# A change to a kernel

A Trainium2 kernel in raw Bass. Each change is traced through the code before it is run; then its result is given, and at the end why.

## The inputs

From the reference program:

~~~python
D_MODEL = 1024
BATCH = 1
SEQ = 256
DEPTH = 2
N_MIXERS = 2
N_RWKV_LAYERS = (DEPTH + N_MIXERS - 1) // N_MIXERS
N_DIFF_LAYERS = DEPTH // N_MIXERS
NORM_EPS = 1e-6
RW_HEAD = 64
RW_HEADS = D_MODEL // RW_HEAD
RW_WIDTH = RW_HEADS * RW_HEAD
RW_N_PROJ = 4
RW_N_MIX = 6
DECAY_LORA = max(32, int(round(1.8 * D_MODEL ** 0.5 / 32)) * 32)
ICLR_LORA = max(32, int(round(1.8 * D_MODEL ** 0.5 / 32)) * 32)
GN_EPS = 64e-5
DA_HEADS = 8
DA_QK_DIM = D_MODEL // DA_HEADS // 2
DA_V_DIM = 2 * DA_QK_DIM
DA_WIDTH = DA_HEADS * DA_V_DIM
DA_SUBLN_EPS = 1e-5
ROPE_THETA = 10000.0
Q_BLOCK = 128
PLE_DIM = 256
N_A_LAYERS = DEPTH // 2
N_B_LAYERS = DEPTH - N_A_LAYERS
D_FF = 2816
FFN_HALF = 0.5
SSM_EXPAND = 2
SSM_D_INNER = SSM_EXPAND * D_MODEL
SSM_HEAD_DIM = 64
SSM_HEADS = SSM_D_INNER // SSM_HEAD_DIM
SSM_GROUPS = 4
SSM_STATE = 128
SSM_CONV = 4
SSM_CHUNK = 256
SSM_CONV_DIM = SSM_D_INNER + 2 * SSM_GROUPS * SSM_STATE
SSM_IN_DIM = SSM_D_INNER + SSM_CONV_DIM + SSM_HEADS
def setup_inputs(seed=0):
    out = dict(first_inputs(seed))
    for name, value in second_inputs(seed + 1).items():
        if name != "x":
            out[name + "_2"] = value
    return out
def setup_inputs(seed=0):
    import zlib
    import numpy as np
    out = dict(_drawn_inputs(seed))
    spreads = {}
    factors = {'rw_w1': 8.0,
     'rw_w2': 8.0,
     'rw_k_k': 2.859,
     'rw_ln_b': 4.516,
     'da_lq1': 5.737,
     'da_lk1': 8.0,
     'da_lq2': 4.596,
     'da_lk2': 7.792,
     'pe_norm': 3.29,
     'ssm_conv_b_2': 5.06,
     'kv_norm_2': 5.269,
     'k_norm_2': 8.0,
     'attn_norm_2': 8.0,
     'q_norm_2': 8.0,
     'sinks_2': 36.324}
    for name, (base, spread) in spreads.items():
        noise = np.random.default_rng([zlib.crc32(name.encode()), seed]).standard_normal(out[name].shape)
        drawn = base * np.exp(spread * noise) if base else spread * noise
        out[name] = __import__('jax').numpy.asarray(drawn.astype(out[name].dtype))
    for name, factor in factors.items():
        out[name] = (out[name] * factor).astype(out[name].dtype)
    return out
~~~

## The kernel

This version passes the check below. Parts that the changes do not touch are left out, as marked.

~~~python
from contextlib import ExitStack
import math
import numpy as np
import concourse.bass as bass
from concourse import mybir
F32 = mybir.dt.float32
F32R = mybir.dt.float32r
ALU = mybir.AluOpType
ACT = mybir.ActivationFunctionType
X = mybir.AxisListType.X
P = 128
T = 256
TT = T // P
D = 1024
# ... lines 15 to 17 left out
COLS = 512
SLAB_K = 4
BANKS = 8
RAW_SLOTS, PART_SLOTS = 3, 3
# ... lines 22 to 25 left out
SSM_H = 32
CONV_ORDER = (4, 5, 0, 1, 2, 3)
# ... lines 28 to 87 left out
    def step(self, ins):
        ins.then_inc(self.sem, 1)
        self.n += 1
        self.last = (self.sem, self.n)
    def settle(self):
        if self.last:
            self.eng.wait_ge(*self.last)
# ... lines 95 to 275 left out
def program(nc, A, out):
# ... lines 277 to 297 left out
    with ExitStack() as ctx:
# ... lines 299 to 304 left out
        xn = sb("xn", [P, TT, D])
# ... lines 306 to 311 left out
        junk = sb("junk", [P, COLS], mybir.dt.bfloat16)
# ... lines 313 to 318 left out
        minus_half = sb("minus_half", [P, 32])
# ... lines 320 to 360 left out
        bias = sb("bias", [P, 16, T], scope=ff)
# ... lines 362 to 367 left out
        sq_tok = sb("sq_tok", [P, TT, D], scope=sw)
        sq_ch = sb("sq_ch", [P, KD, T], scope=sw)
        s_sc = sb("s_sc", [P, 2, 2, T], scope=sw)
        s_pr = sb("s_pr", [P, 2, TT, 2, T], scope=sw)
        s_at = sb("s_at", [P, 2, 3, P], scope=sw)
        s_sm = sb("s_sm", [P, 16, 8], scope=sw)
        sinks = sb("sinks", [P, 16], scope=sw)
        q_norm = sb("q_norm", [P, 64], scope=sw)
# ... lines 376 to 379 left out
        sw_stat = sb("sw_stat", [P, 2, 32], scope=sw)
# ... lines 381 to 407 left out
        gate = sb("gate", [P, TT, D], scope=da)
        rot = sb("rot", [P, TT, D], scope=da)
        q_ch = sb("q_ch", [P, KD, T], scope=da)
        k_ch = sb("k_ch", [P, KD, T], scope=da)
        expo = sb("expo", [P, 2, 2, T], scope=da)
        att = sb("att", [P, 2, TT, T], scope=da)
        att_ch = sb("att_ch", [P, 2, 3, P], scope=da)
        sm = sb("sm", [P, 8 * TT, 8], scope=da)
        lq = sb("lq", [P, 4, 64], scope=da)
        lam = sb("lam", [P, 6], scope=da)
        subln = sb("subln", [P, P], scope=da)
        da_stat = sb("da_stat", [P, 2, 16], scope=da)
# ... lines 420 to 428 left out
        ld_da, ld_ssm, ld_kv, ld_swa = sem("ld_da"), sem("ld_ssm"), sem("ld_kv"), sem("ld_swa")
# ... lines 430 to 440 left out
        def event(*name):
            key = "_".join(map(str, name))
            if key not in named:
                named[key] = sem(key)
            return named[key]
        def ready(eng, *name):
            eng.wait_ge(psum_ready, jobs[name] + 1)
        def consumed(eng, *name):
            j = jobs[name]
            eng.wait_ge(bank_free[j % BANKS], j // BANKS + 1)
        def B(*name):
            return bank[jobs[name] % BANKS]
# ... lines 453 to 463 left out
        def over(x, n):
            return x.unsqueeze(1).broadcast_to([P, n, x.shape[1]])
# ... lines 466 to 491 left out
        def _(sp):
# ... lines 493 to 511 left out
            def load_extras(s):
# ... lines 513 to 523 left out
                if s == "swa":
                    h_done(sp, stage_before.get(s))
                    sp.dma_start(sinks[:, :], A["sinks_2"][0].partition_broadcast(P)).then_inc(ld_swa, 16)
                    sp.dma_start(q_norm[:, :], A["q_norm_2"][0].partition_broadcast(P)).then_inc(ld_swa, 16)
                if s == "da":
# ... lines 529 to 531 left out
                    sp.dma_start(subln[:, :], A["da_subln"][0].partition_broadcast(P)).then_inc(ld_da, 16)
# ... lines 533 to 557 left out
        def _(pool):
            O = Order(pool, pool_step)
            def power(s, what, dst, src, n):
                pool.wait_ge(event(s, what + "_mean"), 1)
                pool.tensor_tensor(dst, src, minus_half[:, 0:n], ALU.pow).then_inc(event(s, what + "_rstd"), 1)
# ... lines 563 to 568 stand in the diff
                                   minus_half[:, 0:2], ALU.pow).then_inc(event(s, "group_rstd"), 1)
            O.step(pool.memset(minus_half[:, :], -0.5))
            O.settle()
            for s in STAGES:
                power(s, "norm", stat[:, 6:8], stat[:, 4:6], 2)
                if s == "rw":
                    power(s, "kap", hstat[:, 1, :, :].rearrange("p t h -> p (t h)"),
                          hstat[:, 0, :, :].rearrange("p t h -> p (t h)"), 32)
                    for w in range(TT):
                        for gg in range(2):
                            for l in range(7):
                                for g in (2 * gg, 2 * gg + 1):
# ... lines 581 to 589 left out
                                    pool.tensor_tensor(level_a[:, g % 2, :, :], ab[:, g % 2, :, 0, :],
                                                       over(C("levels")[:, l * P:(l + 1) * P], 4), ALU.mult) \
                                        .then_inc(event(s, "level_a"), 1)
                                if w == 1 and l == 3:
                                    for t, b in (((0, 0), (0, 1)), ((1, 0),))[gg]:
# ... lines 595 to 601 stand in the diff
                            consumed(pool, s, "xt", i, j)
                        c = slice(i * COLS, (i + 1) * COLS)
                        h8 = slice(8 * i, 8 * i + 8)
                        if i == 0:
                            pool.wait_ge(event(s, "dta"), TT)
                        pool.tensor_tensor(y_tok[:, :, c].rearrange("p t (h c) -> p t h c", c=64),
                                           xs_tok[:, :, c].rearrange("p t (h c) -> p t h c", c=64),
                                           dts[:, 5, :, h8].unsqueeze(3).broadcast_to([P, TT, 8, 64]),
                                           ALU.mult).then_inc(event(s, "x_dt"), 1)
                        pool.wait_ge(event(s, "x_dt"), i + 1)
                        for t in range(TT):
                            x8 = xs_tok[:, t, c].rearrange("p (h c) -> p h c", c=64)
                            pool.tensor_tensor(x8, x8, per_head_in[:, 2, h8].unsqueeze(2).broadcast_to([P, 8, 64]),
                                               ALU.mult).then_inc(event(s, "x_d"), 1)
                    for v in range(SSM_H // 2):
                        pool.wait_ge(event(s, "y_sum"), v + 1)
                        c = slice(v * P, (v + 1) * P)
# ... lines 619 to 623 left out
                if s == "kv":
                    power(s, "head", sw_stat[:, 1, 0:4], sw_stat[:, 0, 0:4], 4)
                    consumed(pool, s, "bias")
                    pool.dma_start(bias_dram, bias_rows[:, :]).then_inc(ld_bias, 16)
                    pool.wait_ge(ld_bias, 16)
# ... lines 629 to 635 stand in the diff
            split = [0]
            def hi_parts(name, count=99):
                while split[0] < min(gemms[name][1], gemms[name][0] + count):
                    n = split[0]
                    _, _, kn, _, cols, _ = slabs[n]
                    act.wait_ge(slab_loaded[n % RAW_SLOTS], 16 * (n // RAW_SLOTS + 1))
                    if n >= PART_SLOTS:
                        slab_released(act, n - PART_SLOTS)
                    act.activation(w_hi[:, n % PART_SLOTS, 0:kn, 0:cols], raw[:, n % RAW_SLOTS, 0:kn, 0:cols],
                                   ACT.Copy).then_inc(slab_hi, 1)
                    split[0] += 1
            def squares(s):
                h_done(act, stage_before.get(s))
                for b in range(2):
                    for t in range(TT):
                        O.step(act.activation(junk[:, :], h[:, t, b * COLS:(b + 1) * COLS], ACT.Square,
                                              accum_out=stat[:, 2 * b + t:2 * b + t + 1]))
# ... lines 653 to 656 left out
            def rstd(s, t):
                if s not in DEFERRED:
                    return 1.0
                if s not in waited_for:
                    act.wait_ge(event(s, "norm_rstd"), 1)
                    waited_for.add(s)
# ... lines 663 to 681 left out
            def rwkv(s):
# ... lines 683 to 694 left out
                def take(x, b):
                    dst = {"r": rw_r, "k": rw_k, "v": rw_v, "g": rw_gate}[x]
# ... lines 697 to 789 left out
            for s in STAGES:
# ... lines 791 to 808 left out
                elif s == "da":
# ... lines 810 to 812 left out
                    dst = [q_tok, q_tok, k_tok, k_tok, v_tok, v_tok, gate, gate]
                    for i in range(8):
                        if i < 7:
                            hi_parts((s, i + 1))
                        if i == 4:
                            act.wait_ge(event(s, "lq_dots"), 1)
                            act.activation(lam[:, 2:4], lam[:, 0:2], ACT.Exp).then_inc(event(s, "lq_exp"), 1)
                        evacuate((s, i), lambda t: dst[i][:, t, (i % 2) * COLS:(i % 2 + 1) * COLS],
# ... lines 821 to 825 left out
                                             ACT.Copy), s, "qk", i)
                    def weigh_values(hd):
                        ready(act, s, "at", hd)
                        frees(act.activation(att_ch[:, hd % 2, :, :],
# ... lines 830 to 835 stand in the diff
                    for hd in range(8):
                        for qt in range(TT):
                            u, n = hd * TT + qt, (qt + 1) * P
                            act.wait_ge(event(s, "max"), u + 1)
                            if u >= 2:
                                act.wait_ge(event(s, "att"), u - 1)
                            for c in range(2):
                                frees(act.activation(expo[:, u % 2, c, 0:n], B(s, "s", hd, qt, c)[:, 0:n], ACT.Exp,
                                                     bias=sm[:, u, 2 + c:3 + c], scale=64 ** -0.5,
# ... lines 845 to 850 stand in the diff
                        if b == 0:
                            activations(s, "dao")
                elif s == "ssm":
                    hi_parts((s, "dt"))
# ... lines 855 to 858 left out
                    hi_parts((s, "z", 0))
# ... lines 860 to 862 left out
                    act.activation(dts[:, 3], dts[:, 2], ACT.Ln, bias=1.0).then_inc(event(s, "dt_log"), 1)
                    for i in range(4):
                        hi_parts((s, "z", i + 1) if i < 3 else (s, "xb", CONV_ORDER[0]))
                        evacuate((s, "z", i), lambda t: z_tok[:, t, i * COLS:(i + 1) * COLS], ACT.Silu)
                    def group_squares(g):
                        act.wait_ge(event(s, "y_gated"), 4 * g + 4)
                        for t in range(TT):
                            act.activation(junk[:, :], y_tok[:, t, g * COLS:(g + 1) * COLS], ACT.Square,
                                           accum_out=ss_stat[:, 0, 2 * g + t:2 * g + t + 1]) \
                                .then_inc(event(s, "group_squares"), 1)
                            act.wait_ge(event(s, "group_squares"), 2 * g + t + 1)
                    def conv_out(i, j):
# ... lines 875 to 877 left out
                        for c in range(2):
                            tile_ = 4 * i + 2 * j + c
                            dst = bc[:, tile_ - 16, :] if i >= 4 else conv_sum[:, n % 2, c, :]
                            act.activation(dst, conv_sum[:, n % 2, c, :], ACT.Silu,
                                           bias=conv_b[:, tile_:tile_ + 1]).then_inc(event(s, "conv_out"), 1)
# ... lines 883 to 907 left out
                    for u in range(SSM_H // 2):
# ... lines 909 to 911 left out
                        for lo2, n2, t in ((0, T, 0), (T, P, 1)):
                            ins = act.activation(seg_slot[u % 3][:, 1, lo2:lo2 + n2],
                                                 B(s, "seg", u, 1)[:, t * P:t * P + n2], ACT.Relu,
                                                 bias=dts[:, 4, t, 2 * u + 1:2 * u + 2], scale=-1.0)
# ... lines 916 to 943 left out
                elif s == "swa":
# ... lines 945 to 956 left out
                    def window_values(pr):
                        for par in range(2):
                            ready(act, s, "at", pr, par)
                            frees(act.activation(s_at[:, par, :, :],
                                                 B(s, "at", pr, par)[:, 0:3 * P].rearrange("p (i q) -> p i q", i=3),
                                                 ACT.Copy), s, "at", pr, par)
                        ready(act, s, "o", pr)
                        frees(act.activation(xn[:, :, pr * P:(pr + 1) * P],
                                             B(s, "o", pr)[:, 0:T].rearrange("p (t c) -> p t c", t=TT),
                                             ACT.Copy), s, "o", pr)
                    for pr in range(8):
                        for qt in range(TT):
                            u, n = pr * TT + qt, (qt + 1) * P
                            act.wait_ge(event(s, "max"), u + 1)
                            if pr >= 2:
                                ready(act, s, "at", pr - 2, 1)
                            for c in range(2):
                                act.activation(s_pr[:, pr % 2, qt, c, 0:n], s_sc[:, u % 2, c, 0:n], ACT.Exp,
                                               bias=s_sm[:, u, 2 + c:3 + c],
                                               accum_out=s_sm[:, u, 4 + c:5 + c]).then_inc(event(s, "exp"), 1)
# ... lines 977 to 982 stand in the diff
                    hi_parts((s, "out", 1))
                elif s.startswith("ffn"):
                    hi_parts((s, "u", 0))
# ... lines 986 to 991 left out
                    for b, (_, cols) in enumerate(blocks):
                        hi_parts((s, "u", b))
                        hi_parts((s, "v", b))
# ... lines 995 to 1004 left out
        def _(dve):
            O = Order(dve, vec_step)
            split = [0]
            def lo_parts(name, count=99):
                while split[0] < min(gemms[name][1], gemms[name][0] + count):
                    n = split[0]
                    _, _, kn, _, cols, _ = slabs[n]
                    dve.wait_ge(slab_hi, n + 1)
                    hi = w_hi[:, n % PART_SLOTS, 0:kn, 0:cols]
                    dve.tensor_tensor(w_lo[:, n % PART_SLOTS, 0:kn, 0:cols], raw[:, n % RAW_SLOTS, 0:kn, 0:cols],
                                      hi.bitcast(F32), ALU.subtract).then_inc(slab_lo, 1)
                    split[0] += 1
# ... lines 1017 to 1023 left out
            def signal(ins, sem_, value):
                ins.then_inc(sem_, 1)
                O.last = (sem_, value)
            def frees_bank(ins, *name):
                frees(ins, *name)
                O.last = (bank_free[jobs[name] % BANKS], jobs[name] // BANKS + 1)
# ... lines 1030 to 1044 left out
            def rstd(s, t):
                if s not in waited_for:
                    dve.wait_ge(event(s, "norm_rstd"), 1)
                    waited_for.add(s)
# ... lines 1049 to 1077 left out
            def add_to_h(name, c0, scale=1.0):
                cols = gemms[name][2]
                for t in range(TT):
                    ready(dve, name, t)
                    dst = h[:, t, c0:c0 + cols]
                    frees_bank(dve.scalar_tensor_tensor(out=dst, in0=B(name, t)[:, 0:cols], scalar=scale, in1=dst,
                                                        op0=ALU.mult, op1=ALU.add), name, t)
            def rwkv(s):
# ... lines 1086 to 1094 left out
                def mix(dst, m, sem_, value):
                    for k in range(KD):
                        ins = dve.scalar_tensor_tensor(out=dst[:, k, :], in0=dx_ch[:, k, :], scalar=mu[:, m, k:k + 1],
# ... lines 1098 to 1100 left out
                    signal(ins, sem_, value)
# ... lines 1102 to 1129 left out
                def per_head(x):
                    return x.rearrange("p t h -> p (t h)").unsqueeze(2).broadcast_to(heads32)
# ... lines 1132 to 1248 left out
            for s in STAGES:
# ... lines 1250 to 1272 left out
                elif s == "da":
# ... lines 1274 to 1286 left out
                    O.step(dve.tensor_scalar(lam[:, 5:6], lam[:, 4:5], -1.0, -LAMBDA_INIT, ALU.mult, ALU.add))
                    for i, x in enumerate((q_tok, k_tok)):
                        for b in range(2):
                            consumed(dve, (s, 2 * i + b), TT - 1)
                        for t in range(TT):
                            xv = x[:, t, :].rearrange("p (g c) -> p g c", c=64)
                            rv = rot[:, t, :].rearrange("p (g c) -> p g c", c=64)
                            cos = C("cos")[:, t * 64:(t + 1) * 64].unsqueeze(1).broadcast_to([P, 16, 64])
                            sin = C("sin")[:, t * 64:(t + 1) * 64].unsqueeze(1).broadcast_to([P, 16, 64])
                            O.step(dve.tensor_tensor(rv[:, :, 0:32], xv[:, :, 32:64], sin[:, :, 0:32], ALU.mult))
                            O.step(dve.tensor_tensor(rv[:, :, 32:64], xv[:, :, 0:32], sin[:, :, 32:64], ALU.mult))
                            O.settle()
                            O.step(dve.tensor_tensor(xv, xv, cos, ALU.mult))
                            O.settle()
                            signal(dve.tensor_tensor(x[:, t, :], x[:, t, :], rot[:, t, :], ALU.add),
# ... lines 1302 to 1348 stand in the diff
                    for b in range(2):
                        add_to_h((s, "out", b), b * COLS)
                        gain_next(s, b)
                elif s == "ssm":
                    norm(s, xn, "scaled")
                    lo_parts((s, "dt"))
                    activations(s)
                    signal(dve.memset(conv_in[:, :, :, 0:3], 0.0), event(s, "padded"), 1)
                    raw_, nabs, ex, lg, one_, dt, dta, nacum = (dts[:, i] for i in range(8))
                    dve.wait_ge(ld_ssm, 16 * 5)
                    for t in range(TT):
                        ready(dve, (s, "dt"), t)
                        frees_bank(dve.tensor_tensor(raw_[:, t, :], B((s, "dt"), t)[:, 0:SSM_H],
                                                     per_head_in[:, 0, :], ALU.add), (s, "dt"), t)
# ... lines 1363 to 1390 left out
                    sums = B(s, "acum")[:, 0:TT * SSM_H].rearrange("p (t h) -> p t h", t=TT)
# ... lines 1392 to 1396 left out
                    for n, i in enumerate(CONV_ORDER):
                        if n < 5:
                            lo_parts((s, "xb", CONV_ORDER[n + 1]), PART_SLOTS)
                        for j in range(2):
                            consumed(dve, (s, "xb", i), j)
                            m = 2 * n + j
                            if m >= 2:
                                dve.wait_ge(event(s, "conv_out"), 2 * (m - 1))
                                prev = CONV_ORDER[n - 1]
                                if prev < 4:
                                    ready(dve, s, "xt", prev, j)
                            for k in range(4):
                                if k:
                                    O.settle()
                                for c in range(2):
                                    tile_ = 4 * i + 2 * j + c
                                    src, dst = conv_in[:, j, c, k:k + T], conv_sum[:, j, c, :]
                                    w_ = conv_w[:, tile_, k:k + 1]
                                    if k == 0:
                                        ins = dve.tensor_scalar(dst, src, w_, None, ALU.mult)
                                    else:
                                        ins = dve.scalar_tensor_tensor(out=dst, in0=src, scalar=w_, in1=dst,
                                                                       op0=ALU.mult, op1=ALU.add)
# ... lines 1420 to 1427 stand in the diff
                        frees_bank(dve.tensor_tensor(cb[:, g, T:T + P], B(s, "cb", g)[:, T:T + P],
                                                     C("tri")[:, 0:P], ALU.mult), s, "cb", g)
                    for j in range(2):
                        consumed(dve, s, "xt", 3, j)
                    def group_mean(g):
                        dve.wait_ge(event(s, "group_squares"), 2 * g + 2)
                        signal(dve.tensor_scalar(ss_stat[:, 0, 2 * g:2 * g + 2], ss_stat[:, 0, 2 * g:2 * g + 2],
                                                 1.0 / COLS, 1e-6, ALU.mult, ALU.add), event(s, "group_mean"), g + 1)
                    def group_scale(g):
# ... lines 1437 to 1439 left out
                        c = slice(g * COLS, (g + 1) * COLS)
                        half = slice(g % 2 * COLS, (g % 2 + 1) * COLS)
# ... lines 1442 to 1449 left out
                    for u in range(SSM_H // 2 + 2):
# ... lines 1451 to 1470 left out
                        if u >= 2:
# ... lines 1472 to 1475 left out
                            ins = dve.tensor_tensor(y_tok[:, :, c], B(s, "y", v)[:, 0:T].rearrange(
# ... lines 1477 to 1492 left out
                elif s == "kv":
# ... lines 1494 to 1496 left out
                    frees_bank(dve.tensor_copy(bias_rows[:, :], B(s, "bias")[0:16, 0:BIAS_N]), s, "bias")
# ... lines 1498 to 1518 left out
                    signal(dve.tensor_scalar(sw_stat[:, 0, 0:4], sw_stat[:, 0, 0:4], 1.0 / 64, 1e-6, ALU.mult,
                                             ALU.add), event(s, "head_mean"), 1)
                    dve.wait_ge(event(s, "head_rstd"), 1)
                    for t in range(TT):
                        for g in range(2):
                            O.step(dve.scalar_tensor_tensor(out=k_tmp[:, t, g, 0, :], in0=k_tmp[:, t, g, 0, :],
                                                            scalar=sw_stat[:, 1, 2 * t + g:2 * t + g + 1],
                                                            in1=k_norm[:, :], op0=ALU.mult, op1=ALU.mult))
                    O.settle()
                    signal(dve.tensor_copy(k_tmp[:, :, :, 1, :].rearrange("p t h c -> p (t h) c"),
                                           k_tmp[:, :, :, 0, :].rearrange("p t h c -> p (t h) c")),
                           event(s, "keys"), 1)
                elif s == "swa":
                    lo_parts((s, "q", 0))
# ... lines 1533 to 1583 stand in the diff
                    for b in range(2):
                        add_to_h((s, "out", b), b * COLS)
                        gain_next(s, b)
                elif s.startswith("ffn"):
# ... lines 1588 to 1621 left out
        def _(pe):
# ... lines 1623 to 1653 left out
            def gemm_by_channel(name, hi, lo_, need):
# ... lines 1655 to 1659 left out
                for j in range(2):
                    o = begin(name, j)
                    for c in range(2):
                        dst = o[:, c * T:(c + 1) * T]
# ... lines 1664 to 1671 left out
            def turn(name, src, k0, nk=2):
                o = begin(*name)
                for k in range(nk):
                    for t in range(TT):
                        c = (k0 + k) * P
                        mm = pe.transpose(o[:, (k * TT + t) * P:(k * TT + t + 1) * P], src[:, t, c:c + P], ident)
                end(mm)
            def turn_activations(s, tag=None, wait=None):
                if wait:
                    wait()
                for i in range(4):
                    if wait is None and i % 2 == 0:
                        pe.wait_ge(event(s, "scaled"), 2 * (i // 2 + 1) if s in DEFERRED else TT)
                    turn((tag or s, "turn", i), xn, 2 * i)
# ... lines 1686 to 1706 left out
            def rwkv(s):
# ... lines 1708 to 1732 left out
                for w in range(TT):
                    for gg in range(2):
# ... lines 1735 to 1806 left out
                        for g in pair:
                            consumed(pe, s, "u", w, g)
                            o = begin(s, "y", w, g)
                            for pp in range(2):
# ... lines 1811 to 1814 left out
                                for par in range(2):
                                    c = 64 * par
                                    dst = o[:, pp * P + c:pp * P + c + 64]
# ... lines 1818 to 1838 left out
            for s in STAGES:
# ... lines 1840 to 1851 left out
                elif s == "da":
# ... lines 1853 to 1859 left out
                    def weigh_values(hd):
                        pe.wait_ge(event(s, "att"), 2 * (hd + 1))
# ... lines 1862 to 1872 left out
                    for hd in range(8):
                        for qt in range(TT):
                            for c in range(2):
                                o = begin(s, "s", hd, qt, c)
                                rows_ = slice(64 * c, 64 * c + 64)
                                pe.matmul(o[:, 0:(qt + 1) * P], q_ch[rows_, hd, qt * P:(qt + 1) * P],
                                          k_ch[rows_, hd, 0:(qt + 1) * P], start=True, stop=False)
                                end(pe.matmul(o[:, qt * P:(qt + 1) * P], ident, C("causal"), start=False, stop=True))
# ... lines 1881 to 1887 stand in the diff
                    turn_activations(s)
                    gemm((s, "dt"), x_hi[0], x_lo[0], turned(s))
                    dta = dts[:, 6]
                    for i in range(4):
# ... lines 1892 to 1898 left out
                    def turn_conv(i):
                        n = CONV_ORDER.index(i)
# ... lines 1901 to 1919 left out
                    for u in range(SSM_H // 2 + 2):
# ... lines 1921 to 1927 left out
                        if u >= 2:
# ... lines 1929 to 1932 left out
                            for c in range(2):
                                x_ = slice((2 * v + c) * 64, (2 * v + c + 1) * 64)
                                w_ = seg_slot[v % 3][:, c, :]
                                pe.matmul(o[:, c * 64:c * 64 + 64], w_[:, 0:P], y_tok[:, 0, x_], start=True, stop=True)
                                dst = o[:, P + c * 64:P + c * 64 + 64]
# ... lines 1938 to 1965 left out
                                           C("flip"), start=True, stop=True)
                    end(mm)
                elif s == "swa":
# ... lines 1969 to 1976 stand in the diff
                    def window_values(pr):
                        pe.wait_ge(event(s, "att"), 4 * (pr + 1))
                        for par in range(2):
                            o = begin(s, "at", pr, par)
                            for i, (qt, kt) in enumerate(((0, 0), (1, 0), (1, 1))):
                                mm = pe.transpose(o[:, i * P:(i + 1) * P],
                                                  s_pr[:, pr % 2, qt, par, kt * P:(kt + 1) * P], ident)
                            end(mm)
                        o = begin(s, "o", pr)
                        for par in range(2):
                            consumed(pe, s, "at", pr, par)
# ... lines 1988 to 2057 left out
~~~

## The check

Each version is built for the chip and then run in the instruction-level simulator with its race detector on. The run must end, and the outputs must be finite and agree with the reference within bounds. A version can fail by a data race, a semaphore race, a deadlock, NaN or inf, wrong values, a read of memory that it has not written, or a refusal by the build. The simulator fills memory that was never written with NaN and refuses most reads of bytes that still belong to an earlier tile. The race detector takes semaphore waits and drains, with what follows from them, as order. Queue order serves between TensorE's matmuls and transposes, except in the row-tile case below; on another engine it does not order a compute instruction's write after an earlier compute instruction's read, whatever the distance. It also counts as data races, when nothing orders them, two engines on one PSUM bank and 32-partition quadrant, reads included; two matmuls from different row tiles of one tiling mode into one bank and quadrant; and two Pool instructions in which different Q7 cores both read or both write the same 16 partitions, the cores being counted from each operand's start partition. A wait on an engine's compute instruction covers its earlier compute instructions. Most reads of SBUF or PSUM bytes last written under another tensor's name are refused, padding included.

## Change 1, to the kernel above

~~~diff
--- before.py
+++ after.py
@@ -563,6 +563,10 @@
             def group_power(s, t, b):
                 h8 = slice(8 * b, 8 * b + 8)
                 power(s, "group%d%d" % (t, b), hstat[:, 1, t, h8], hstat[:, 2, t, h8], 8)
+            def half_power(s, dst, n, b):
+                pool.wait_ge(event(s, "head_mean"), b + 1)
+                pool.tensor_tensor(dst[:, 1, b * n:(b + 1) * n], dst[:, 0, b * n:(b + 1) * n],
+                                   minus_half[:, 0:n], ALU.pow).then_inc(event(s, "head_rstd"), 1)
             def ssm_group_power(s, g):
                 pool.wait_ge(event(s, "group_mean"), g + 1)
                 pool.tensor_tensor(ss_stat[:, 1, 2 * g:2 * g + 2], ss_stat[:, 0, 2 * g:2 * g + 2],
@@ -595,7 +599,15 @@
                                         group_power(s, t, b)
                     group_power(s, 1, 1)
                 if s == "da":
-                    power(s, "head", da_stat[:, 1, :], da_stat[:, 0, :], 16)
+                    for hd in range(8):
+                        consumed(pool, s, "o", hd)
+                        if hd == 0:
+                            pool.wait_ge(event(s, "gate_gained"), 1)
+                        c = slice(hd * P, (hd + 1) * P)
+                        pool.tensor_tensor(xn[:, :, c], xn[:, :, c], gate[:, :, c], ALU.mult) \
+                            .then_inc(event(s, "head_gated"), 1)
+                        if hd in (5, 7):
+                            half_power(s, da_stat, 8, hd // 7)
                 if s == "ssm":
                     for i in range(4):
                         for j in range(2):
@@ -629,7 +641,8 @@
                     pool.dma_start(bias[:, :, :], bass.AP(bias_dram.tensor, 0, [[1, P], [BIAS_N, 16], [1, T]])) \
                         .then_inc(ld_bias, 16)
                 if s == "swa":
-                    power(s, "head", sw_stat[:, 1, :], sw_stat[:, 0, :], 32)
+                    for b in range(2):
+                        half_power(s, sw_stat, 16, b)
         @block.scalar
         def _(act):
             O = Order(act, act_step)
@@ -830,6 +843,11 @@
                                              B(s, "at", hd)[:, 0:3 * P].rearrange("p (i q) -> p i q", i=3),
                                              ACT.Copy), s, "at", hd)
                         ready(act, s, "o", hd)
+                        for t in range(TT):
+                            n = 8 * (hd // 4) + 4 * t + hd % 4
+                            act.activation(junk[:, 0:P], B(s, "o", hd)[:, t * P:(t + 1) * P], ACT.Square,
+                                           accum_out=da_stat[:, 0, n:n + 1]).then_inc(event(s, "head_squares"), 1)
+                            act.wait_ge(event(s, "head_squares"), 2 * hd + t + 1)
                         frees(act.activation(xn[:, :, hd * P:(hd + 1) * P],
                                              B(s, "o", hd)[:, 0:T].rearrange("p (t c) -> p t c", t=TT),
                                              ACT.Copy), s, "o", hd)
@@ -845,6 +863,8 @@
                                                      accum_out=sm[:, u, 4 + c:5 + c]), s, "s", hd, qt, c)
                         if hd:
                             weigh_values(hd - 1)
+                        if hd == 4:
+                            hi_parts((s, "out", 0), PART_SLOTS)
                     weigh_values(7)
                     for b in range(2):
                         hi_parts((s, "out", b))
@@ -977,6 +997,8 @@
                             act.activation(s_sm[:, u, 0:2], s_sm[:, u, 0:2], ACT.Exp).then_inc(event(s, "exp"), 1)
                         if pr:
                             window_values(pr - 1)
+                        if pr == 4:
+                            hi_parts((s, "out", 0), PART_SLOTS)
                     window_values(7)
                     hi_parts((s, "out", 0))
                     activations(s, "swao")
@@ -1302,47 +1324,60 @@
                                    event(s, "roped"), 2 * i + t + 1)
                         lo_parts((s, 5 + i))
                     lo_parts((s, 7))
-                    for u in range(8 * TT):
-                        hd, qt = u // TT, u % TT
-                        n = (qt + 1) * P
-                        for c in range(2):
-                            ready(dve, s, "s", hd, qt, c)
-                            O.step(dve.tensor_reduce(sm[:, u, c:c + 1], B(s, "s", hd, qt, c)[:, 0:n], X, ALU.max))
-                        O.settle()
-                        signal(dve.tensor_scalar(sm[:, u, 2:4], sm[:, u, 0:2], -(64 ** -0.5), None, ALU.mult),
-                               event(s, "max"), u + 1)
-                        for c in range(2):
-                            consumed(dve, s, "s", hd, qt, c)
-                        O.step(dve.reciprocal(sm[:, u, 6:8], sm[:, u, 4:6]))
-                        O.settle()
-                        O.step(dve.tensor_scalar(sm[:, u, 7:8], sm[:, u, 7:8], lam[:, 5:6], None, ALU.mult))
-                        O.settle()
-                        O.step(dve.tensor_scalar(expo[:, u % 2, 1, 0:n], expo[:, u % 2, 1, 0:n], sm[:, u, 7:8],
-                                                 None, ALU.mult))
-                        O.settle()
-                        if hd >= 2 and qt == 0:
-                            ready(dve, s, "at", hd - 2)
-                        signal(dve.scalar_tensor_tensor(out=att[:, hd % 2, qt, 0:n], in0=expo[:, u % 2, 0, 0:n],
-                                                        scalar=sm[:, u, 6:7], in1=expo[:, u % 2, 1, 0:n],
-                                                        op0=ALU.mult, op1=ALU.add), event(s, "att"), u + 1)
-                    consumed(dve, s, "o", 7)
-                    O.step(dve.tensor_tensor(rot[:, :, :], xn[:, :, :], xn[:, :, :], ALU.mult))
-                    O.settle()
-                    heads = rot[:, :, :].rearrange("p t (h c) -> p (t h) c", c=P)
-                    O.step(dve.tensor_reduce(da_stat[:, 0, :], heads, X, ALU.add))
-                    O.settle()
-                    signal(dve.tensor_scalar(da_stat[:, 0, :], da_stat[:, 0, :], 1.0 / P, 1e-5, ALU.mult, ALU.add),
-                           event(s, "head_mean"), 1)
                     consumed(dve, (s, 7), TT - 1)
                     gv = gate[:, :, :].rearrange("p t (h c) -> p (t h) c", c=P)
-                    xv = xn[:, :, :].rearrange("p t (h c) -> p (t h) c", c=P)
-                    O.step(dve.tensor_tensor(gv, gv, subln[:, :].unsqueeze(1).broadcast_to([P, 16, P]), ALU.mult))
                     O.settle()
-                    O.step(dve.tensor_tensor(xn[:, :, :], xn[:, :, :], gate[:, :, :], ALU.mult))
-                    dve.wait_ge(event(s, "head_rstd"), 1)
-                    O.settle()
-                    signal(dve.tensor_tensor(xv, xv, da_stat[:, 1, :].unsqueeze(2).broadcast_to([P, 16, P]),
-                                             ALU.mult), event(s, "heads"), 1)
+                    signal(dve.tensor_tensor(gv, gv, subln[:, :].unsqueeze(1).broadcast_to([P, 16, P]), ALU.mult),
+                           event(s, "gate_gained"), 1)
+                    def heads_mean(b):
+                        dve.wait_ge(event(s, "head_squares"), 8 * (b + 1))
+                        c = slice(8 * b, 8 * b + 8)
+                        signal(dve.tensor_scalar(da_stat[:, 0, c], da_stat[:, 0, c], 1.0 / P, 1e-5, ALU.mult, ALU.add),
+                               event(s, "head_mean"), b + 1)
+                    def heads_scaled(b):
+                        dve.wait_ge(event(s, "head_gated"), 4 * (b + 1))
+                        dve.wait_ge(event(s, "head_rstd"), b + 1)
+                        for t in range(TT):
+                            xv = xn[:, t, b * COLS:(b + 1) * COLS].rearrange("p (h c) -> p h c", c=P)
+                            n = 8 * b + 4 * t
+                            signal(dve.tensor_tensor(xv, xv, da_stat[:, 1, n:n + 4].unsqueeze(2).broadcast_to(
+                                [P, 4, P]), ALU.mult), event(s, "heads"), 2 * b + t + 1)
+                    for u in range(8 * TT + 1):
+                        if u < 8 * TT:
+                            hd, qt = u // TT, u % TT
+                            n = (qt + 1) * P
+                            for c in range(2):
+                                ready(dve, s, "s", hd, qt, c)
+                                O.step(dve.tensor_reduce(sm[:, u, c:c + 1], B(s, "s", hd, qt, c)[:, 0:n], X, ALU.max))
+                            O.settle()
+                            signal(dve.tensor_scalar(sm[:, u, 2:4], sm[:, u, 0:2], -(64 ** -0.5), None, ALU.mult),
+                                   event(s, "max"), u + 1)
+                        if u == 12:
+                            lo_parts((s, "out", 0), PART_SLOTS - 1)
+                        if u == 11:
+                            heads_mean(0)
+                        if u:
+                            v = u - 1
+                            hd, qt = v // TT, v % TT
+                            n = (qt + 1) * P
+                            for c in range(2):
+                                consumed(dve, s, "s", hd, qt, c)
+                            O.step(dve.reciprocal(sm[:, v, 6:8], sm[:, v, 4:6]))
+                            O.settle()
+                            O.step(dve.tensor_scalar(sm[:, v, 7:8], sm[:, v, 7:8], lam[:, 5:6], None, ALU.mult))
+                            O.settle()
+                            O.step(dve.tensor_scalar(expo[:, v % 2, 1, 0:n], expo[:, v % 2, 1, 0:n], sm[:, v, 7:8],
+                                                     None, ALU.mult))
+                            O.settle()
+                            if hd >= 2 and qt == 0:
+                                ready(dve, s, "at", hd - 2)
+                            signal(dve.scalar_tensor_tensor(out=att[:, hd % 2, qt, 0:n], in0=expo[:, v % 2, 0, 0:n],
+                                                            scalar=sm[:, v, 6:7], in1=expo[:, v % 2, 1, 0:n],
+                                                            op0=ALU.mult, op1=ALU.add), event(s, "att"), v + 1)
+                        if u == 15:
+                            heads_scaled(0)
+                    heads_mean(1)
+                    heads_scaled(1)
                     lo_parts((s, "out", 0))
                     activations(s, "dao")
                     lo_parts((s, "out", 1))
@@ -1420,8 +1455,8 @@
                                     if k < 3 or c == 0:
                                         O.step(ins)
                             signal(ins, event(s, "convolved"), m + 1)
-                        if n < 5:
-                            lo_parts((s, "xb", CONV_ORDER[n + 1]))
+                            if n < 5:
+                                lo_parts((s, "xb", CONV_ORDER[n + 1]))
                     for g in range(4):
                         ready(dve, s, "cb", g)
                         O.step(dve.tensor_tensor(cb[:, g, 0:T], B(s, "cb", g)[:, 0:T], C("tri"), ALU.mult))
@@ -1533,51 +1568,68 @@
                     activations(s)
                     mean_square(s)
                     lo_parts((s, "q", 1))
+                    dve.wait_ge(ld_swa, 32)
+                    def queries_scaled(b):
+                        dve.wait_ge(event(s, "head_rstd"), b + 1)
+                        O.settle()
+                        signal(dve.tensor_tensor(per_head(sq_tok, b), per_head(sq_tok, b),
+                                                 per_head(sw_stat, b)[:, 1].unsqueeze(3).broadcast_to([P, TT, 8, 64]),
+                                                 ALU.mult), event(s, "queries"), b + 1)
+                    def per_head(x, b):
+                        if x is sw_stat:
+                            return x[:, :, 16 * b:16 * b + 16].rearrange("p i (t h) -> p i t h", t=TT)
+                        return x[:, :, b * COLS:(b + 1) * COLS].rearrange("p t (h c) -> p t h c", c=64)
                     for b in range(2):
                         consumed(dve, (s, "q", b), TT - 1)
-                    dve.wait_ge(ld_swa, 32)
-                    def sw_heads(x):
-                        return x[:, :, :].rearrange("p t (h c) -> p (t h) c", c=64)
-                    O.step(dve.tensor_tensor(xn[:, :, :], sq_tok[:, :, :], sq_tok[:, :, :], ALU.mult))
-                    O.settle()
-                    O.step(dve.tensor_reduce(sw_stat[:, 0, :], sw_heads(xn), X, ALU.add))
-                    O.settle()
-                    signal(dve.tensor_scalar(sw_stat[:, 0, :], sw_stat[:, 0, :], 1.0 / 64, 1e-6, ALU.mult, ALU.add),
-                           event(s, "head_mean"), 1)
-                    O.step(dve.tensor_tensor(sw_heads(sq_tok), sw_heads(sq_tok), over(q_norm[:, :], 32), ALU.mult))
-                    dve.wait_ge(event(s, "head_rstd"), 1)
-                    O.settle()
-                    signal(dve.tensor_tensor(sw_heads(sq_tok), sw_heads(sq_tok),
-                                             sw_stat[:, 1, :].unsqueeze(2).broadcast_to([P, 32, 64]), ALU.mult),
-                           event(s, "queries"), 1)
+                        c = slice(b * COLS, (b + 1) * COLS)
+                        O.step(dve.tensor_tensor(xn[:, :, c], sq_tok[:, :, c], sq_tok[:, :, c], ALU.mult))
+                        O.settle()
+                        O.step(dve.tensor_reduce(per_head(sw_stat, b)[:, 0], per_head(xn, b), X, ALU.add))
+                        O.settle()
+                        sums = sw_stat[:, 0, 16 * b:16 * b + 16]
+                        signal(dve.tensor_scalar(sums, sums, 1.0 / 64, 1e-6, ALU.mult, ALU.add),
+                               event(s, "head_mean"), b + 1)
+                        for t in range(TT):
+                            q8 = per_head(sq_tok, b)[:, t]
+                            O.step(dve.tensor_tensor(q8, q8, over(q_norm[:, :], 8), ALU.mult))
+                        if b:
+                            queries_scaled(b - 1)
+                    queries_scaled(1)
                     dve.wait_ge(ld_bias, 32)
-                    for u in range(8 * TT):
-                        pr, qt = u // TT, u % TT
-                        n = (qt + 1) * P
-                        if u >= 2:
-                            dve.wait_ge(event(s, "exp"), 3 * (u - 1))
-                        for c in range(2):
-                            ready(dve, s, "s", pr, qt, c)
-                            frees_bank(dve.scalar_tensor_tensor(
-                                out=s_sc[:, u % 2, c, 0:n], in0=B(s, "s", pr, qt, c)[:, 0:n], scalar=64 ** -0.5,
-                                in1=bias[:, 2 * pr + c, 0:n], op0=ALU.mult, op1=ALU.add), s, "s", pr, qt, c)
-                        O.settle()
-                        m_, sink = s_sm[:, u, 6:8], sinks[:, 2 * pr:2 * pr + 2]
-                        O.step(dve.tensor_reduce(m_, s_sc[:, u % 2, :, 0:n], X, ALU.max))
-                        O.settle()
-                        O.step(dve.tensor_tensor(m_, m_, sink, ALU.max))
-                        O.settle()
-                        O.step(dve.tensor_scalar(s_sm[:, u, 2:4], m_, -1.0, None, ALU.mult))
-                        signal(dve.tensor_tensor(s_sm[:, u, 0:2], sink, m_, ALU.subtract), event(s, "max"), u + 1)
-                        dve.wait_ge(event(s, "exp"), 3 * (u + 1))
-                        O.step(dve.tensor_tensor(s_sm[:, u, 4:6], s_sm[:, u, 4:6], s_sm[:, u, 0:2], ALU.add))
-                        O.settle()
-                        O.step(dve.reciprocal(s_sm[:, u, 6:8], s_sm[:, u, 4:6]))
-                        O.settle()
-                        for c in range(2):
-                            v = s_pr[:, pr % 2, qt, c, 0:n]
-                            signal(dve.tensor_scalar(v, v, s_sm[:, u, 6 + c:7 + c], None, ALU.mult),
-                                   event(s, "att"), 2 * u + c + 1)
+                    for u in range(8 * TT + 1):
+                        if u < 8 * TT:
+                            pr, qt = u // TT, u % TT
+                            n = (qt + 1) * P
+                            if u >= 2:
+                                dve.wait_ge(event(s, "exp"), 3 * (u - 1))
+                            for c in range(2):
+                                ready(dve, s, "s", pr, qt, c)
+                                frees_bank(dve.scalar_tensor_tensor(
+                                    out=s_sc[:, u % 2, c, 0:n], in0=B(s, "s", pr, qt, c)[:, 0:n], scalar=64 ** -0.5,
+                                    in1=bias[:, 2 * pr + c, 0:n], op0=ALU.mult, op1=ALU.add), s, "s", pr, qt, c)
+                            O.settle()
+                            m_, sink = s_sm[:, u, 6:8], sinks[:, 2 * pr:2 * pr + 2]
+                            O.step(dve.tensor_reduce(m_, s_sc[:, u % 2, :, 0:n], X, ALU.max))
+                            O.settle()
+                            O.step(dve.tensor_tensor(m_, m_, sink, ALU.max))
+                            O.settle()
+                            O.step(dve.tensor_scalar(s_sm[:, u, 2:4], m_, -1.0, None, ALU.mult))
+                            signal(dve.tensor_tensor(s_sm[:, u, 0:2], sink, m_, ALU.subtract), event(s, "max"), u + 1)
+                        if u == 12:
+                            lo_parts((s, "out", 0), PART_SLOTS - 1)
+                        if u:
+                            v = u - 1
+                            pr, qt = v // TT, v % TT
+                            n = (qt + 1) * P
+                            dve.wait_ge(event(s, "exp"), 3 * (v + 1))
+                            O.step(dve.tensor_tensor(s_sm[:, v, 4:6], s_sm[:, v, 4:6], s_sm[:, v, 0:2], ALU.add))
+                            O.settle()
+                            O.step(dve.reciprocal(s_sm[:, v, 6:8], s_sm[:, v, 4:6]))
+                            O.settle()
+                            for c in range(2):
+                                w_ = s_pr[:, pr % 2, qt, c, 0:n]
+                                signal(dve.tensor_scalar(w_, w_, s_sm[:, v, 6 + c:7 + c], None, ALU.mult),
+                                       event(s, "att"), 2 * v + c + 1)
                     lo_parts((s, "out", 0))
                     activations(s, "swao")
                     lo_parts((s, "out", 1))
@@ -1881,7 +1933,9 @@
                         if hd:
                             weigh_values(hd - 1)
                     weigh_values(7)
-                    turn_activations(s, "dao", lambda: pe.wait_ge(event(s, "heads"), 1))
+                    for i in range(4):
+                        pe.wait_ge(event(s, "heads"), 2 * (i // 2 + 1))
+                        turn(("dao", "turn", i), xn, 2 * i)
                     for b in range(2):
                         gemm((s, "out", b), x_hi[0], x_lo[0], turned("dao"))
                 elif s == "ssm":
@@ -1969,8 +2023,8 @@
                     turn_activations(s)
                     for b in range(2):
                         gemm((s, "q", b), x_hi[0], x_lo[0], turned(s))
-                    pe.wait_ge(event(s, "queries"), 1)
                     for i in range(4):
+                        pe.wait_ge(event(s, "queries"), i // 2 + 1)
                         turn((s, "qt", i), sq_tok, 2 * i)
                     consumed(pe, s, "qt", 3)
                     consumed(pe, "kv", "kt")
~~~

### Trace

1. The hunks, in order.
- Pool `half_power`: one half of `da_stat` or `sw_stat`, semaphores `head_mean` and `head_rstd`.
- Pool da: `power` becomes eight per-head products `xn * gate`, with `head_gated`.
- Pool swa: two half powers of 16 columns.
- ACT da: two Squares per head into `junk` and `da_stat`, with `head_squares`; early `hi_parts` at `hd == 4`.
- ACT swa: early `hi_parts` at `pr == 4`.
- DVE da: `gate_gained`, means, scales, and a loop in which `max` runs one unit ahead of `att`.
- DVE ssm: `lo_parts` moves into the j loop.
- DVE swa: queries by halves, and the same one-unit lead.
- PE: `heads` and `queries` waited on by halves.

2. da loop, slots. ACT at unit u waits `max >= u+1` and `att >= u-1` before it writes `expo[u % 2]`. DVE at u emits max u+1, then finishes v = u-1.
- u=0: max 1 only.
- u=1: max 2, then v=0 gives att 1.
- u=2: max 3; ACT needs att 1, which came at u=1.
- u=16: only v=15, att 16.

Does the lead let `expo` be overwritten early? ACT at u needs v = u-2 done, and that unit is the last reader of the slot, so no.

3. Could PE and DVE wait on each other? PE emits s(hd), then `weigh_values(hd - 1)`, which waits `att >= 2*hd`. That value comes from v = 2hd-1 in DVE iteration 2hd, which first needs s(hd,0), already queued ahead on PE. The job order has six per head, so s(hd,0,0) at J reuses the bank of J-8 = at(hd-3), and s(hd,1,1) reuses that of J-5 = s(hd-1,0,1). ACT frees both without needing anything later. `ready(dve, s, "at", hd - 2)` with hd from v is met by PE one head earlier. No cycle.

4. The waits placed inside the DVE loop.
- u=11, `heads_mean(0)`: `head_squares >= 8` needs o(0..3). ACT handles o(3) after exp of u=9, needing max 10, att 8 and PE's `att >= 8`; all are given by u=9.
- u=12, `lo_parts`: D=1024 with SLAB_K=4 makes two slabs, split by ACT right after o(3). Slab n needs n-3 released, which belongs to projections that PE ran before any score.
- u=15, `heads_scaled(0)`: Pool raises `head_rstd` to 1 after hd=5 (5//7=0), which needs o(5). ACT handles it after exp 13, with att 12 from u=12.

Each is met by work that does not need the waiting instruction. The end waits (16 squares, 8 gated, rstd 2) follow the loop.

5. `da_stat` columns: n = 8*(hd//4) + 4*t + hd%4. For hd=0, t=0 this is 0; hd=5, t=1 gives 8+4+1=13; hd=7, t=1 gives 15. The scale reads n = 8b+4t through n+4 against four heads of token t, so 13 is head 5, token 1. Mean and power use the halves 0:8 and 8:16. The indices agree.

6. Who touches `xn`? ACT copies o(hd) into column block hd with `frees`. Pool waits `consumed(pool, s, "o", hd)`, then multiplies in place; DVE waits `head_gated >= 4*(b+1)`, so 4 heads, 512 columns; PE waits `heads >= 2*(i//2+1)`, and turns 0 and 1 read columns 0 to 511. The squares come from PSUM before gating; the old statistics, from `xn`, were also taken before gating. The product is still o × gate × subln × rstd. Pool operands are all in SBUF and start at partition 0, so the Q7 cores keep their own partitions.

7. `gate`: ACT writes it in evacuations 6 and 7; DVE waits `consumed(dve, (s, 7), TT - 1)` before multiplying by `subln`, and Pool waits `gate_gained`. The load wait for `subln` would stand in the left-out lines 1274 to 1286; the removed block held no such wait.

8. `junk`: is each Square ordered after the last write to it? `act.wait_ge(event(s, "head_squares"), 2 * hd + t + 1)` follows each one, so writes are completed in turn. Earlier norm Squares lie behind the norm statistics that led to the `max` events. The bank is read by ACT alone at that time, Square then copy, and only the copy frees it. Reading PSUM from ScalarE is legal by the Trainium skill's page on PSUM. The accumulator output goes to its own column.

9. swa queries. Layout 16b + 8t + h: `per_head(sw_stat, b)[:, 0]` is [P,2,8], matching the reduction of [P,2,8,64]. Half b writes `xn` after `consumed` of q block b, hence after PE's turns of `xn`. `O.settle()` after the square orders its read of `sq_tok` before the `q_norm` product. `queries_scaled(0)` at b=1 settles the products and waits rstd 1. `queries` goes 1, 2, and PE turn i waits i//2+1 for columns of that half.

10. swa loop. At u the wait `exp >= 3*(u-1)` covers unit u-2, the last reader of `s_sc[u % 2]`. `m_` in columns 6:8 is overwritten by the reciprocal for v only after `exp >= 3*(v+1)`, which ACT reaches after `max` v+1, so the subtract that read it is complete. `att` reaches 4*(pr+1) at v = 2pr+1, in DVE iteration 2pr+2, which needs s(pr+1,0). PE's loop over `pr` is left out; ACT issues exps first and `window_values(pr - 1)` after them, and da's PE loop has the like order. With the order s(pr) first, iteration 16 needs no score and the tail drains.

11. ssm: `lo_parts` for the next `xb` had its first PART_SLOTS slabs at the top. With two slabs per gemm, both are already split, so the move emits nothing.

12. Forecast: nothing found fails. The riskiest new access is Pool's in-place `xn` product between ACT's copy and DVE's scale; `consumed(pool, s, "o", hd)` and the `head_gated` wait close it. What remains is the unseen PE loop in swa and the semaphore total, where a deadlock or a refusal could hide. A pass is expected.

Verdict before the run: it passes the check (chance of passing: 83 in 100).

### Result

The version passed the check.

## Why change 1 passed

A near version deadlocked:

~~~text
DeadlockException: Deadlock detected!
simulate(): machine quiescent with 18 timeline(s) still parked — deadlock:
  core 0 I-1554: parked on SemWait { wait: SyncWait { sync_type: semaphore, id: 195, ant_name: Some("da_max"), wait_mode: sem_ge_imm, wait_value: Some(10), wait_reg: None }, receive_overhead_ns: 4 }
  core 0 I-170: parked on SemWait { wait: SyncWait { sync_type: semaphore, id: 117, ant_name: Some("slab_lo"), wait_mode: sem_ge_imm, wait_value: Some(43), wait_reg: None }, receive_overhead_ns: 0 }
[cut]
~~~

From that version to this one:

~~~diff
--- before.py
+++ after.py
@@ -1353,5 +1353,5 @@
                             signal(dve.tensor_scalar(sm[:, u, 2:4], sm[:, u, 0:2], -(64 ** -0.5), None, ALU.mult),
                                    event(s, "max"), u + 1)
-                        if u == 8:
+                        if u == 12:
                             lo_parts((s, "out", 0), PART_SLOTS - 1)
                         if u == 11:
@@ -1616,5 +1616,5 @@
                             O.step(dve.tensor_scalar(s_sm[:, u, 2:4], m_, -1.0, None, ALU.mult))
                             signal(dve.tensor_tensor(s_sm[:, u, 0:2], sink, m_, ALU.subtract), event(s, "max"), u + 1)
-                        if u == 10:
+                        if u == 12:
                             lo_parts((s, "out", 0), PART_SLOTS - 1)
                         if u:
~~~

The place in which the two versions differ is the early split of the output weights. In `lo_parts`, DVE waits `dve.wait_ge(slab_hi, n + 1)`. ACT runs `hi_parts((s, "out", 0), PART_SLOTS)` only at the end of `hd == 4`, after exp of u=8 and u=9 and `weigh_values(3)`. Exp of u=9 needs `max` 10, which DVE signals in its own iteration u=9.

`if u == 12:` puts the wait after `max` 13 and `att` 11, so exp 9 (max 10, att 8) and o(3) (att 8) are already provided for.

In the near version the line was `if u == 8:`. DVE had then signalled only `max` 9, and stood waiting for `slab_hi`, while ACT needed `max` 10 to reach the split. The message shows `da_max` parked at 10, exactly that value. The parked `slab_lo` wait at 43 is likely a follower; its engine is not printed.

The rule comes from the code: an in-order engine must not wait on something whose producer needs a later signal of that same engine. The message confirms it.

The other waits inside the da loop hold as well: 8 `head_squares` at u=11 need only max 10 and att 8; `head_rstd` 1 at u=15 needs max 14 and att 12.

On a chip. No chip run of this version is shown, and a pass in the simulator leaves that open.

The trace in hindsight. The forecast was right. Step 4 decided it: its u=12 item puts ACT's split after o(3), and its u=11 item gives max 10 and att 8 as the needs, provided by u=9. Step 2 supplies the counts.

Step 10 omits the swa `lo_parts` at u=12; recounted, ACT's split after `window_values(3)` needs max 10 (u=9) and att 16 (v=7, in u=8), so it holds too. The swa PE order in step 10 was a guess from left-out lines, step 7's `subln` load wait is unseen, and step 11's two slabs per gemm rest on partly left-out code. The pass settles the doubts of step 12 for this run: the swa PE loop and the semaphore total.

To carry over. When weight splitting is moved into a pipelined loop of two in-order engines, compare the signal that the producer needs to reach its split with the last one the waiting engine has issued before its wait. Here ACT needs `max` 10, so DVE's wait must come after its iteration u=9 has signalled.
